# A change to a kernel

A Trainium2 kernel in Tile. Each change is traced through the code before it is run; then its result is given, and at the end why.

## The inputs

From the reference program:

~~~python
D_MODEL = 1024
BATCH = 1
SEQ = 512
DEPTH = 1
SSM_GROUP = 16
SSM_WIDTH = D_MODEL // 2
SSM_GROUPS = SSM_WIDTH // SSM_GROUP
SSM_STATE = 64
CONV_WIDTH = D_MODEL
CONV_K = 3
D_FF = 4 * D_MODEL
NORM_EPS = 1e-6
DT_MIN = 1e-3
DT_MAX = 1e-1
SPLIT_SIZES = (SSM_WIDTH, CONV_WIDTH, CONV_WIDTH, CONV_WIDTH, D_MODEL, D_MODEL)
IN_COLS = sum(SPLIT_SIZES)
SPLIT_POINTS = tuple(int(v) for v in np.cumsum(SPLIT_SIZES)[:-1])
CTX_LEN = 256
GRID_W = 64
MIX_W = D_MODEL
F_W = MIX_W // 2
F_GROUPS = 4
F_GROUP_W = F_W // F_GROUPS
DN_W = MIX_W - F_W
DN_HEADS = 4
DK = DN_W // DN_HEADS
DV = DN_W // DN_HEADS
QK_W = DN_HEADS * DK
V_W = DN_HEADS * DV
CONV_CH = 2 * QK_W + V_W
W_IN = F_W + CONV_CH + V_W + 4 * DN_HEADS
CHUNK = 64
N_GROUPS = 4
EXPERTS_PER_GROUP = 8
N_EXPERTS = N_GROUPS * EXPERTS_PER_GROUP
TOP_K = 2
D_EXPERT = D_MODEL // 2
MOE_BLOCK = 128
EPS = 1e-6
_drawn_inputs = setup_inputs
def setup_inputs(seed=0):
    out = dict(first_inputs(seed))
    for name, value in second_inputs(seed + 1).items():
        if name != "x":
            out[name + "_2"] = value
    return out
def setup_inputs(seed=0):
    import zlib
    import numpy as np
    out = dict(_drawn_inputs(seed))
    spreads = {}
    factors = {'lam_re': 64.0,
     'lam_im': 30.208,
     'log_dt': 28.752,
     'ssm_b_re': 39.779,
     'ssm_b_im': 31.544,
     'ssm_c_re': 38.712,
     'ssm_c_im': 40.552,
     'conv_b': 4.546,
     'norm_mlp_g': 2.725,
     'ctx_2': 5.347,
     'c_ctx_2': 8.0,
     'b_mod_2': 4.131,
     'norm1_g_2': 7.313,
     'onorm_g_2': 8.0,
     'norm2_g_2': 4.418,
     'b_group_2': 8.0,
     'b_router_2': 25.938,
     'final_g_2': 8.456}
    for name, (base, spread) in spreads.items():
        noise = np.random.default_rng([zlib.crc32(name.encode()), seed]).standard_normal(out[name].shape)
        drawn = base * np.exp(spread * noise) if base else spread * noise
        out[name] = __import__('jax').numpy.asarray(drawn.astype(out[name].dtype))
    for name, factor in factors.items():
        out[name] = (out[name] * factor).astype(out[name].dtype)
    return out
~~~

## The kernel

This version passes the check below. Parts that the changes do not touch are left out, as marked.

~~~python
import math
import numpy as np
from contextlib import ExitStack
import concourse.bass as bass
from concourse import mybir
F32 = mybir.dt.float32
F32R = mybir.dt.float32r
BF16 = mybir.dt.bfloat16
I32 = mybir.dt.int32
AF = mybir.ActivationFunctionType
ALU = mybir.AluOpType
PSUM = bass.MemoryType.PSUM
P = 128
D = 1024
T = 512
KD = D // P
MAGIC = 1.5 * 2.0 ** 23
FILL = 1
# ... lines 19 to 25 stand in the diff
def consts_np():
    f32 = np.float32
    p = np.arange(P)
    q = p % 64
    j64 = np.arange(64)
    j32 = np.arange(32)
    parts = {}
    parts["ident"] = np.eye(P)
    same = (p[:, None] // 64) == (p[None, :] // 64)
# ... lines 35 to 46 left out
    parts["iota"] = np.tile(np.arange(T), (P, 1))
    parts["tok"] = np.stack([p + P * t - T for t in range(4)], 1)
    out, off, cols = {}, {}, 0
    for k, v in parts.items():
        off[k] = (cols, v.shape[1])
        cols += v.shape[1]
    out["c_pack"] = np.concatenate([v.astype(f32) for v in parts.values()], 1)
    def cs(num, den):
        a = 2 * np.pi * ((num % den).astype(np.float64)) / den
        return np.cos(a).astype(f32), np.sin(a).astype(f32)
    c, s = cs(p[:, None] * p[None, :], P)
# ... lines 58 to 60 left out
    for par in range(2):
        c, s = cs(t[:, None] * (2 * t[None, :] + par), T)
# ... lines 63 to 68 left out
class Kern:
    def __init__(self, tc, es, ins):
        self.tc, self.nc, self.es, self.ins = tc, tc.nc, es, ins
# ... lines 72 to 77 left out
    def pool(self, name, bufs=1, space=None, es=None, **kw):
        es = es or self.es
        if space is None:
            return es.enter_context(self.tc.tile_pool(name=name, bufs=bufs, **kw))
        return es.enter_context(self.tc.tile_pool(name=name, bufs=bufs, space=space, **kw))
# ... lines 83 to 93 left out
    def weights(self, w, r0, kt, c0, cols):
# ... lines 95 to 98 left out
        for c in range(0, cols, P):
            H = self.wp.tile([P, 8, P], F32R, tag="wh", bufs=2, name=self.nm("wh"))
            L = self.wp.tile([P, 8, P], F32R, tag="wl", bufs=2, name=self.nm("wl"))
            nc.scalar.copy(H[:, :kt], W[:, :kt, c:c + P])
            self.lsub.tensor_sub(L[:, :kt], W[:, :kt, c:c + P], f(H[:, :kt]))
            yield H, L
    def acc3(self, ps, H, L, aH, aL, kt, sl=slice(None)):
# ... lines 106 to 111 left out
    def dense(self, w, aH, aL, consume, c0, ncols, r0=0, kt=8, fill=0):
        m = 0
        for c in range(c0, c0 + ncols, 256):
            for H, L in self.weights(w, r0, kt, c, 256):
                ps = self.pp.tile([P, T], F32, tag="acc", bufs=3, name=self.nm("acc"))
# ... lines 117 to 120 left out
    def split(self, src, H, L):
        self.nc.scalar.copy(H, src)
        self.nc.vector.tensor_sub(L, src, f(H))
    def rsqrt(self, out, v, w, q, scale, eps):
        V = self.nc.vector
        V.tensor_scalar(w, v, scale, eps, op0=ALU.mult, op1=ALU.add)
# ... lines 127 to 131 left out
    def sums(self, out, sq, nt):
        for t in range(nt):
            self.nc.tensor.matmul(out[:, t:t + 1], sq[:, t * P:(t + 1) * P], self.ones[:, 0:1], start=True, stop=True,
                                  skip_group_check=True)
    def spread(self, ps, r, nt):
        nc = self.nc
        pt = self.pp.tile([P, T], F32, tag="tp", bufs=1, name=self.nm("tp"))
        nc.tensor.transpose(pt[:nt, :P], r, self.ident)
        rt = self.cp.tile([4, P], F32, tag="rt", bufs=2, name=self.nm("rt"))
        nc.vector.tensor_copy(rt[:nt], pt[:nt, :P])
        for t in range(nt):
            nc.tensor.matmul(ps[:, t * P:(t + 1) * P], self.ident[:nt, t:t + 1].broadcast_to([nt, P]), rt[:nt],
                             start=True, stop=True, skip_group_check=True)
    def small4(self, n=4):
        return [self.cp.tile([P, n], F32, tag=f"sm{n}{i}", bufs=2, name=self.nm("sm")) for i in range(3)]
    def exp_small(self, pool, out, x, shape, tag):
        nc = self.nc
        k = pool.tile(shape, F32, tag=tag + "k", name=self.nm("ek"))
        r = pool.tile(shape, F32, tag=tag + "r", name=self.nm("er"))
        x0 = pool.tile(shape, F32, tag=tag + "x", name=self.nm("ex"))
        ki = pool.tile(shape, I32, tag=tag + "i", name=self.nm("ei"))
# ... lines 153 to 170 left out
    def setup(self):
# ... lines 172 to 175 left out
        self.es.enter_context(self.wes)
        self.wp = self.pool("wts", es=self.wes, side="right")
        self.pp = self.pool("ps", space=PSUM, es=self.ppes)
        self.lsub = nc.vector
        pk = self.cp.tile([P, ins["c_pack"].shape[1]], F32, name="pk")
        nc.scalar.dma_start(pk, ins["c_pack"])
        self.c = {k: pk[:, o:o + n] for k, (o, n) in COFF.items()}
        self.ident = self.c["ident"]
# ... lines 184 to 186 left out
        tp = self.pool("setup", es=tes)
        rows = [("b_in", 44), ("norm_mix_g", 8), ("conv_b", 8), ("conv_w", 24), ("norm_mlp_g", 8),
# ... lines 189 to 194 left out
        for name, n in rows:
            a = ins[name]
            while len(a.shape) > 2:
                a = a[0]
            if len(a.shape) == 2:
# ... lines 200 to 210 left out
        pt = self.pp.tile([P, T], F32, tag="tp", bufs=1, name=self.nm("tp"))
# ... lines 212 to 215 left out
    def transpose(self, out, in_, eng=None):
        nc = self.nc
        pt = self.pp.tile([P, T], F32, tag="tp", bufs=1, name=self.nm("tp"))
        nc.tensor.transpose(pt[:, :P], in_, self.ident)
        (eng or nc.vector).tensor_copy(out, pt[:, :P])
    def load_rows(self, ap, tag, pool=None):
        xt = (pool or self.ap_).tile([P, 4, D], F32, tag=tag, name=self.nm("xt"))
# ... lines 223 to 227 left out
            pt = self.pp.tile([P, T], F32, tag="acc", bufs=3, name=self.nm("acc"))
# ... lines 229 to 231 left out
    def load_x(self, ap):
        nc = self.nc
        ss, rr, rw, rq = (self.cp.tile([P, 4], F32, name="x" + n) for n in ("ss", "rr", "rw", "rq"))
        xt = self.load_rows(ap, "D")
        for t in range(4):
            sq = self.a2.tile([P, D], F32, tag="F", name=f"sq{t}")
# ... lines 238 to 248 left out
    def s5_prep(self, kp, sp):
# ... lines 250 to 256 left out
        for g2 in range(2):
            src = ins["log_dt"][0].rearrange("(j g) -> g j", g=2)[g2:g2 + 1, :]
            nc.scalar.dma_start(ldt[64 * g2:64 * g2 + 64, :], src.to_broadcast([64, 16]))
        V = nc.vector
# ... lines 261 to 265 left out
        V.tensor_scalar(k, k, MAGIC, None, op0=ALU.subtract)
# ... lines 267 to 273 left out
        V.tensor_scalar(q, r, 0.25, None, op0=ALU.mult)
# ... lines 275 to 279 left out
        V.scalar_tensor_tensor(s4, s4, 1.0, q, op0=ALU.add, op1=ALU.mult)
# ... lines 281 to 285 left out
        V.tensor_scalar(c4, c4, 1.0, None, op0=ALU.add)
# ... lines 287 to 316 left out
        V.tensor_tensor(fa, abB, f(ph).unsqueeze(2).broadcast_to(FS), op=ALU.mult)
        V.tensor_scalar(fb, fa, MAGIC, MAGIC, op0=ALU.add, op1=ALU.subtract)
        V.tensor_sub(fa, fa, fb)
        V.tensor_tensor(fb, abB, pl.unsqueeze(2).broadcast_to(FS), op=ALU.mult)
# ... lines 321 to 357 left out
    def s5(self, sp, u, zH, zL):
        nc = self.nc
        V, G = nc.vector, nc.gpsimd
        S = [P, T]
        def t(tag, bufs=1):
            return sp.tile(S, F32, tag=tag, bufs=bufs, name=self.nm(tag))
        st = {}
        for j in range(16):
# ... lines 366 to 372 left out
            sn, cs = t("sn", 2), t("cs", 2)
# ... lines 374 to 419 left out
    def block1(self):
        nc, ins = self.nc, self.ins
        V, A = nc.vector, nc.scalar
        B = [P, KD, T]
# ... lines 424 to 435 left out
        es = ExitStack()
# ... lines 437 to 448 left out
        cH = ap_.tile(B, F32R, tag="D", name="cH")
        cL = ap_.tile(B, F32R, tag="E", name="cL")
        cw, cb = self.v["conv_w"], self.v["conv_b"]
# ... lines 452 to 478 left out
        yb = a2.tile(B, F32, tag="F", name="yb")
# ... lines 480 to 502 left out
        mH = ap_.tile(B, F32R, tag="D", name="mH")
# ... lines 504 to 514 left out
        self.hT = hT = hp.tile(B, F32, tag="hT", name="hT")
        self.sqa = hp.tile([P, T], F32, tag="sq", bufs=3, name="sqa")
        self.sqb = hp.tile([P, T], F32, tag="sq", bufs=3, name="sqb")
# ... lines 518 to 520 left out
        sq = self.sqa
# ... lines 522 to 541 left out
            fH = ap_.tile(B, F32R, tag="D", name=self.nm("fH"))
# ... lines 543 to 550 left out
                ps = self.pp.tile([P, T], F32, tag="acc", bufs=3, name=self.nm("acc"))
# ... lines 552 to 604 left out
    def mod(self):
        nc, ins = self.nc, self.ins
        with ExitStack() as es:
# ... lines 608 to 624 left out
            for n in range(3):
                ps = self.pp.tile([P, T], F32, tag="q", bufs=4, name=self.nm("mod"))
                for k in range(8):
                    Wf = mp.tile([P, 2048], F32, tag="wm", bufs=2, name=self.nm("wm"))
                    nc.gpsimd.dma_start(Wf, w[k * P:(k + 1) * P, n * 2048:(n + 1) * 2048])
                    for a in range(4):
                        nc.tensor.matmul(ps[32 * a:32 * a + 32, :], cT[:, k, :], Wf[:, a * 512:(a + 1) * 512],
                                         start=(k == 0), stop=(k == 7), tile_position=(0, 32 * a),
                                         skip_group_check=True)
                    if k % 2:
                        yield
                rows = mp.tile([P, 512], F32, tag="rows", bufs=1, name=self.nm("rows"))
# ... lines 637 to 650 left out
        V, A = nc.vector, nc.scalar
        S = [P, nt, 8]
        n = nt * P
        ps = self.pp.tile([P, T], F32, tag="acc", bufs=3, name=self.nm("acc"))
# ... lines 655 to 657 left out
        pt = self.pp.tile([P, T], F32, tag="tp", bufs=1, name=self.nm("tp"))
# ... lines 659 to 661 left out
        def t_(n):
            return dp.tile(S, F32, tag=n, name=self.nm(n))
# ... lines 664 to 669 left out
        A.activation(e, e, AF.Ln, bias=1.0)
        V.scalar_tensor_tensor(g, gx, 0.0, e, op0=ALU.max, op1=ALU.add)
        V.tensor_tensor(g, g, self.ea.unsqueeze(1).broadcast_to(S), op=ALU.mult)
        V.tensor_scalar(g, g, -1.0, None, op0=ALU.mult)
        return beta, g
    def delta(self, dp, nt, kT, k_tok, v_tok, beta, g, qT, Sb, fresh, E, oT):
        nc = self.nc
        V, A, M = nc.vector, nc.scalar, nc.tensor
        n = nt * P
        HT = 4 * nt
# ... lines 680 to 682 left out
        def t_(tag, shape, dt=F32, bufs=1):
            return dp.tile(shape, dt, tag=tag, bufs=bufs, name=self.nm(tag))
# ... lines 685 to 688 left out
        ps = q_("gc")
        for d in range(2):
            o = ps[:, :nt * 8].rearrange("p (t c) -> p t c", c=8)[:, :, 4 * d:4 * d + 4]
            M.matmul(o, c["triF" if d == 0 else "triB"], g[:, :, 4 * d:4 * d + 4], start=True, stop=True,
                     skip_group_check=True)
# ... lines 694 to 698 left out
        V.tensor_tensor(egl, gl_ps, gc, op=ALU.subtract)
# ... lines 700 to 703 left out
        pt = self.pp.tile([P, T], F32, tag="tp", bufs=1, name=self.nm("tp"))
# ... lines 705 to 729 left out
        A.activation(Zf, Zf, AF.Exp, scale=-1.0)
# ... lines 731 to 767 left out
        NI = 2 * HT
# ... lines 769 to 785 left out
        for i in range(31):
            S_ = [P, 31 - i, i + 1]
# ... lines 788 to 796 left out
        D = {0: x1[:, :HT], 1: x2[:, HT:NI]}
# ... lines 798 to 805 left out
        for step in range(2):
            res = [q_("cp") for _ in range(nb2)]
            for i in range(NI):
                d, a = divmod(i, HT)
                for par in range(2):
                    src = slice(64 * par + 32 * (1 - d), 64 * par + 32 * (1 - d) + 32)
                    dst = slice(64 * par + 32 * d, 64 * par + 32 * d + 32)
                    b, o = divmod(i * 32, 512)
                    if step == 0:
                        lhs, rhs, rows = m[src, d, a, 32 * d:32 * d + 32], Dt[d][src, a], src
                    else:
                        lhs, rhs, rows = D[d][dst, a], Pq[d][dst, a], dst
# ... lines 818 to 853 left out
        if qT is not None:
            it = Zv
# ... lines 856 to 873 left out
        for r in range(nch):
            fc = {0: r, 1: nch - 1 - r}
            es = esr[:, r]
# ... lines 877 to 914 left out
            if qT is not None:
                po = q_("o")
                at = [divmod(fc[d], 2) for d in range(2)]
# ... lines 918 to 940 left out
        ps = self.pp.tile([P, T], F32, tag="tp", bufs=1, name=self.nm("tp"))
# ... lines 942 to 944 left out
        pt = self.pp.tile([P, T], F32, tag="q", bufs=4, name=self.nm("pt"))
# ... lines 946 to 949 left out
        pt = self.pp.tile([P, T], F32, tag="tp", bufs=1, name=self.nm("tp"))
# ... lines 951 to 955 left out
        pt = self.pp.tile([P, T], F32, tag="tp", bufs=1, name=self.nm("tp"))
# ... lines 957 to 959 left out
    def ctx_path(self, xp):
        nc, ins = self.nc, self.ins
        V, A = nc.vector, nc.scalar
# ... lines 963 to 972 left out
        ss, rr, rw, rq = (gp.tile([P, 2], F32, name="c" + n) for n in ("ss", "rr", "rw", "rq"))
        for t in range(2):
            sq = xp.tile([P, D], F32, tag="csq", name=self.nm("csq"))
# ... lines 976 to 996 left out
        for p_ in pads:
# ... lines 998 to 1003 left out
            ps = self.pp.tile([P, T], F32, tag="acc", bufs=3, name=self.nm("acc"))
# ... lines 1005 to 1029 left out
    def x_path(self):
        nc, ins = self.nc, self.ins
        V, A, M, Q = nc.vector, nc.scalar, nc.tensor, nc.gpsimd
        B = [P, KD, T]
        nt = 4
        hT, hp = self.hT, self.hp
# ... lines 1036 to 1043 left out
            return hp.tile([P, T], F32, tag="sq", bufs=3, name=self.nm("y"))
        def acc_():
            return self.pp.tile([P, T], F32, tag="acc", bufs=3, name=self.nm("acc"))
# ... lines 1047 to 1050 left out
        ps = acc_()
# ... lines 1052 to 1064 left out
        for k in range(KD):
            y = y_()
            V.tensor_mul(y, hT[:, k], pb)
            A.activation(y, y, AF.Identity, scale=G[:, k:k + 1], bias=mx[:, k:k + 1])
            self.split(y, xH[:, k], xL[:, k])
        des = ExitStack()
        dp = self.pool("dl", es=des)
# ... lines 1072 to 1079 left out
        def conv(tile_i, ps, out):
            nt_ = PET[tile_i // 4]
            pad = pads[tile_i % 2]
            A.copy(pad[:, 1:9, 1:65], ps.rearrange("p (a b) -> p a b", b=64))
# ... lines 1084 to 1088 left out
            for n in range(nt_):
                A.activation(dg[:, n], self.ident, AF.Copy, scale=cols[n])
# ... lines 1091 to 1096 left out
        def behind(i, end):
            last = []
            def take(m, ps):
                y = y_()
                conv(i + m, ps, y)
                if last:
                    end(*last.pop())
                last.append((m, y))
                if m == 3:
                    end(*last.pop())
# ... lines 1107 to 1111 left out
        def end_q(m, y):
            A.activation(qT[:, m], y, AF.Silu)
            A.activation(y, qT[:, m], AF.Square)
# ... lines 1115 to 1121 left out
        self.rsqrt(r1, e_, *self.small4()[1:], 1.0 / D, 1e-6)
        pb = self.pp.tile([P, T], F32, tag="q", bufs=4, name=self.nm("bc"))
        self.spread(pb, r1, nt)
        for k in range(KD):
            V.scalar_tensor_tensor(hT[:, k], hT[:, k], gF[:, k:k + 1], pb, op0=ALU.mult, op1=ALU.mult)
        nc.scalar.dma_start(x2d, hT)
        E = hp.tile([P, 8, T], F32, tag="hT", name="E")
        late, Sb = {}, [self.S0]
        def oT_():
            late["o"] = dp.tile([P, 4, T], F32, tag="qT", name="oT")
            Sb.append(dp.tile([P, 8, P], F32, tag="pad0", name="S1"))
# ... lines 1133 to 1149 left out
        c1 = hp.tile([P, 2, 256], F32R, tag="sq", bufs=3, name="dft1")
# ... lines 1151 to 1158 left out
        self.dense(w, xH, xL, lambda m, ps: A.copy(fT[:, m], ps), 0, 512)
# ... lines 1160 to 1166 left out
        for m in range(4):
# ... lines 1168 to 1172 left out
            for b in range(2):
                p1 = acc_()
                for i in range(2):
                    sl = slice((2 * b + i) * P, (2 * b + i + 1) * P)
# ... lines 1177 to 1181 left out
                A.copy(FH[:, 2 * b:2 * b + 2], pv)
                V.tensor_sub(FL[:, 2 * b:2 * b + 2], pv, f(FH[:, 2 * b:2 * b + 2]))
            p2 = acc_()
            for par in range(2):
                o = p2[:, 256 * par:256 * par + 256]
                k = 0
                for tau in range(2):
                    for cs in range(2):
                        fh = FH[:, 2 * par + tau, cs * P:(cs + 1) * P]
                        fl = FL[:, 2 * par + tau, cs * P:(cs + 1) * P]
                        M.matmul(o, fh, d2H[:, tau, par, cs], start=(k == 0), stop=False)
                        M.matmul(o, fh, d2L[:, tau, par, cs], start=False, stop=False)
                        M.matmul(o, fl, d2H[:, tau, par, cs], start=False, stop=(k == 3))
# ... lines 1195 to 1198 left out
            A.activation(hv, pv, AF.Copy, scale=1.0 / 256)
# ... lines 1200 to 1204 left out
        self.dense(ins["w_out_2"][0], mF, mFl, take_1, 0, D, kt=4)
# ... lines 1206 to 1208 left out
        on = self.v["onorm_g_2"]
        r, w_, q_ = self.small4(16)
        for t in range(nt):
            sq = y_()
            A.activation(sq, o_tok[:, t], AF.Square)
            V.tensor_reduce(w_[:, 4 * t:4 * t + 4], sq.rearrange("p (h e) -> p h e", h=4), axis=mybir.AxisListType.X,
# ... lines 1215 to 1218 left out
        for t in range(nt):
            o4 = o_tok[:, t].rearrange("p (h e) -> p h e", h=4)
            V.tensor_tensor(o4, o4, r[:, 4 * t:4 * t + 4].unsqueeze(2).broadcast_to([P, 4, P]), op=ALU.mult)
        for h in range(4):
            pt = self.pp.tile([P, T], F32, tag="q", bufs=4, name=self.nm("ot"))
            for t in range(nt):
                M.transpose(pt[:, t * P:(t + 1) * P], o_tok[:, t, h * P:(h + 1) * P], self.ident)
            V.scalar_tensor_tensor(zd[:, h], pt, on[:, 0:1], zd[:, h], op0=ALU.mult, op1=ALU.mult)
            self.split(zd[:, h], mO[:, h], mOl[:, h])
        des.close()
        self.rp = rp = self.pool("rt")
        self.wr = rp.tile([P, 8, 36], F32, name="wr")
        self.br = rp.tile([P, 36], F32, name="br")
        for nm_, o, n in (("group", 0, 4), ("router", 4, 32)):
# ... lines 1233 to 1239 stand in the diff
        self.sh2 = mx[:, 24:32]
        V.tensor_scalar(G2, mx[:, 32:40], 1.0, None, op0=ALU.add)
        V.tensor_mul(G2, G2, self.v["norm2_g_2"])
        ps = self.pp.tile([P, T], F32, tag="tp", bufs=1, name=self.nm("tp"))
        for k in range(KD):
            M.matmul(ps[:, :36], mx[:, 24 + k:25 + k].broadcast_to([P, P]), self.wr[:, k], start=(k == 0), stop=(k == KD - 1))
        V.tensor_add(self.br, self.br, ps[:, :36])
        V.tensor_tensor(self.wr, self.wr, G2.unsqueeze(2).broadcast_to([P, 8, 36]), op=ALU.mult)
        lt_ps = self.pp.tile([P, T], F32, tag="q", bufs=4, name="lt")
        def take_2(m, ps):
            V.scalar_tensor_tensor(hs[m], ps, mx[:, 16 + m:17 + m], h3[:, m], op0=ALU.mult, op1=ALU.add)
            if m == 0:
                A.activation(sq, hs[m], AF.Square)
            else:
                s = y_()
                A.activation(s, hs[m], AF.Square)
                V.tensor_add(sq, sq, s)
            for h in range(2):
                M.matmul(lt_ps[64 * h:64 * h + 36, :256], self.wr[:, m], hs[m][:, 256 * h:256 * h + 256], start=(m == 0),
                         stop=(m == KD - 1), tile_position=(0, 64 * h), skip_group_check=True)
            if m % 4 == 3:
                for t in range(4):
                    ps = self.pp.tile([P, T], F32, tag="q", bufs=4, name=self.nm("x3"))
                    for k in range(4):
                        M.transpose(ps[:, k * P:(k + 1) * P], hs[m - 3 + k][:, t * P:(t + 1) * P], self.ident)
                    A.copy(self.acc[:, t, P * (m - 3):P * (m + 1)], ps)
        self.dense(ins["w_out_2"][0], mO, mOl, take_2, 0, D, r0=512, kt=4)
        ps = acc_()
# ... lines 1268 to 1274 stand in the diff
        nc, ins = self.nc, self.ins
        V, A, M = nc.vector, nc.scalar, nc.tensor
        rp = self.rp
        self.rank = rp.tile([P, 4, 32], F32, name="rank")
        self.vals = vals = rp.tile([P, 4, 16, 6], F32R, name="vals")
        self.toks = rp.tile([P, 4, 2], F32R, name="toks")
        self.extra = rp.tile([1, 33], I32, name="extra")
        self.both = rp.tile([1, 16], I32, name="both")
        self.xmd = self.dr.tile([T + 1, D], F32, name="xmd")
        es = ExitStack()
        self.ew.append(self.pool("ewb", reuse_waits="tile"))
        self.lp = self.pool("lists")
        xp = self.pool("rtmp", es=es, side="right")
        one, tri = xp.tile([P, P], BF16, name="oneb"), xp.tile([P, P], BF16, name="trib")
        V.tensor_copy(one, self.ones)
        V.tensor_copy(tri, self.c["triS"])
        lt = xp.tile([36, T], F32, name="lts")
        for h in range(2):
            A.copy(lt[:, 256 * h:256 * h + 256], lt_ps[64 * h:64 * h + 36, :256])
        lg_ps = self.pp.tile([P, T], F32, tag="tp", bufs=1, name="lg")
        for t in range(4):
# ... lines 1296 to 1305 stand in the diff
        cnt = [0]
        def t_(*shape, dt=F32):
            cnt[0] += 1
            return xp.tile([P, *shape], dt, name=f"rt{cnt[0]}")
        L = t_(4, 36)
        V.tensor_tensor(L, lg_ps[:, :144].rearrange("p (t c) -> p t c", c=36),
                        r2.unsqueeze(2).broadcast_to([P, 4, 36]), op=ALU.mult)
        V.tensor_tensor(L, L, self.br.unsqueeze(1).broadcast_to([P, 4, 36]), op=ALU.add)
        X = mybir.AxisListType.X
        iota = self.c["iota"]
        def bc(a, n):
            return a.unsqueeze(2).broadcast_to([P, 4, n])
        def first_max(a, n):
            m, q, pm, oh = t_(4), t_(4, n), t_(4), t_(4, n)
            V.tensor_reduce(m, a, axis=X, op=ALU.max)
            V.tensor_tensor(q, a, bc(m, n), op=ALU.is_equal)
            V.scalar_tensor_tensor(q, q, -100.0, iota[:, :n].unsqueeze(1).broadcast_to([P, 4, n]),
                                   op0=ALU.mult, op1=ALU.add)
            V.tensor_reduce(pm, q, axis=X, op=ALU.min)
            V.tensor_tensor(oh, q, bc(pm, n), op=ALU.is_equal)
            return m, oh
# ... lines 1327 to 1334 left out
        def pick(e, oh, n):
            q, s = t_(4, n), t_(4)
            V.tensor_mul(q, e, oh)
# ... lines 1338 to 1343 left out
        ogB = og.unsqueeze(3).broadcast_to(S4)
# ... lines 1345 to 1353 left out
        def spread(a, b):
            V.tensor_tensor(a.rearrange("p t (g e) -> p t g e", g=4), ogB, b.unsqueeze(2).broadcast_to(S4), op=ALU.mult)
        V.tensor_add(oh12, o1, o2)
        spread(mk, oh12)
        V.tensor_copy(self.toks, self.c["tok"].unsqueeze(2).broadcast_to([P, 4, 2]))
        V.tensor_copy(vals[:, :, :, 0:2], self.c["tok"].unsqueeze(2).unsqueeze(3).broadcast_to([P, 4, 16, 2]))
        rk = self.pp.tile([P, T], F32, tag="q", bufs=4, name="rk")
        M.matmul(rk[:, :128], tri, mk, start=True, stop=False, skip_group_check=True)
        for n in (3, 2, 1):
            M.matmul(rk[:, 32 * (4 - n):128], one, mk[:, :n], start=False, stop=(n == 1), skip_group_check=True)
        for t in range(4):
            M.matmul(rk[0:1, 128:160], one[:, 0:1], mk[:, t], start=(t == 0), stop=(t == 3), skip_group_check=True)
        V.scalar_tensor_tensor(self.rank, rk[:, :128].rearrange("p (t e) -> p t e", e=32), 1.0, mk,
                               op0=ALU.add, op1=ALU.mult)
        V.tensor_scalar(self.rank, self.rank, -1.0, None, op0=ALU.add)
        ov, q = t_(32)[0:1], t_(1)[0:1]
        V.tensor_scalar(ov, rk[0:1, 128:160], 1.0 / 32, -2.0 + 0.5 - 1.0 / 64, op0=ALU.mult, op1=ALU.add)
        V.tensor_scalar(ov, ov, MAGIC, MAGIC, op0=ALU.add, op1=ALU.subtract)
        V.tensor_scalar(ov, ov, 0.0, None, op0=ALU.max)
        V.tensor_copy(self.extra[:, :32], ov)
        V.tensor_reduce(q, ov, axis=X, op=ALU.max)
        V.tensor_copy(self.extra[:, 32:33], q)
        o4 = ov.rearrange("p (a c b) -> p b a c", a=2, c=2)
        V.tensor_tensor(self.both.rearrange("p (b a) -> p b a", a=2), o4[:, :, :, 0], o4[:, :, :, 1], op=ALU.add)
# ... lines 1378 to 1387 left out
        V.tensor_tensor(w12, o1, bc(p1, 8), op=ALU.mult)
        V.tensor_tensor(e2, o2, bc(p2, 8), op=ALU.mult)
# ... lines 1390 to 1392 left out
        v4 = vals.rearrange("p t (b a) v -> p t a b v", a=2)
# ... lines 1394 to 1398 left out
        es.close()
    def moe(self, out):
        nc, ins, tc = self.nc, self.ins, self.tc
        V, A, M = nc.vector, nc.scalar, nc.tensor
        X = mybir.AxisListType.X
        mp = self.pool("moe", reuse_waits="tile")
        pp = self.pool("mps", space=PSUM)
        acc = self.acc
        wg, wu, wd = (ins[f"w_{n}_2"][0] for n in ("gate", "up", "down"))
# ... lines 1408 to 1416 stand in the diff
            return pp.tile([P, 512], F32, tag=tag, bufs=bufs, name=self.nm(tag))
        def expert(i):
            return i % 4 * 8 + i // 4
        def load(i):
            e = expert(i)
            ts = []
            for w, k0, n in ((wu, 0, 4), (wg, 0, 4), (wu, 4, 4), (wg, 4, 4), (wd, 0, 2), (wd, 2, 2)):
                c = self.chunk % NW
                self.chunk += 1
                tl = self.ew[c >= NA].tile([P, 2048], F32, tag=f"ew{c}", name=self.nm("ew"))
                if UNGATED < self.chunk <= NW:
                    A.copy(tl[0:1, 0:1], go)
                nc.sync.dma_start(tl.rearrange("p (k c) -> p k c", k=n),
                                  w[e, k0 * P:(k0 + n) * P].rearrange("(k p) c -> p k c", p=P))
                ts.append(tl.rearrange("p (k c) -> p k c", k=n))
            return ts
        def onehot(p):
            oh = t_("oh", [P, 4, P], F32R, 2, self.lp)
            V.tensor_tensor(oh.rearrange("p t (e s) -> p t e s", e=2),
                            iota[:, :64].unsqueeze(1).unsqueeze(1).broadcast_to([P, 4, 2, 64]),
                            ranks(p).unsqueeze(3).broadcast_to([P, 4, 2, 64]),
                            op=ALU.is_equal)
            return oh
        def per_slot(oh, v):
            pw = p_("cb", 3)
            for t in range(4):
                M.matmul(pw[:, :v.shape[-1]], oh[:, t], v[:, t], start=(t == 0), stop=(t == 3))
            return pw
        def gather(out_, idx):
            nc.gpsimd.indirect_dma_start(
                out=out_, out_offset=None, in_=self.xmd,
                in_offset=bass.IndirectOffsetOnAxis(ap=idx, axis=0))
        def index(pw, tag):
            idx = t_("idx" + tag, [P, 1], I32, 2, self.lp)
            V.tensor_scalar(idx, pw[:, 0:1], float(T), None, op0=ALU.add)
            return idx
        def listed(pw, n, tag):
            w = t_("wv" + tag, [P, 2, 2], F32, 4)
            V.tensor_scalar(w[:, :, 0], pw[:, 0:1].broadcast_to([P, 2]), float(T), None, op0=ALU.add)
            V.tensor_reduce(w[:, :, 1], pw[:, 2:6].rearrange("p (e v) -> p e v", e=2), axis=X, op=ALU.add)
# ... lines 1457 to 1460 left out
        def fetch(p, oh):
            pw = per_slot(oh, self.vals[:, :, p])
            gather(xt, index(pw, ""))
            return listed(pw, 64, "")
        def columns():
            for hf in range(2):
                ps = p_("xt", 2)
                for k in range(4):
                    kk = 4 * hf + k
                    M.transpose(ps[:, k * P:(k + 1) * P], xt[:, kk * P:(kk + 1) * P], self.ident)
                for k in range(4):
# ... lines 1472 to 1478 stand in the diff
                    M.matmul(gu[64 * j:64 * j + 64], xs[:, k, s0:s0 + 64], ws[2 * (k // 4) + j][:, k % 4],
                             start=(k == 0), stop=(k == 7), tile_position=(0, 64 * j), skip_group_check=True)
            A.activation(sg, gu[64:], AF.Silu)
            V.tensor_mul(hid, gu[:64], sg)
        def hidden():
            pt = p_("tr", 1)
            for q in range(4):
                M.transpose(pt[:, q * 64:(q + 1) * 64], hid[:, q * P:(q + 1) * P], self.ident[:64, :64])
# ... lines 1487 to 1506 stand in the diff
            for j in js:
                cs = slice(512 * j, 512 * j + 512)
# ... lines 1509 to 1558 stand in the diff
            for q in range(4):
# ... lines 1560 to 1612 stand in the diff
        with tc.high_priority():
            ohs = [onehot(p) for p in range(2)]
            pw = per_slot(ohs[0], self.toks)
            gather(xt, index(pw, ""))
            go = t_("go", [1, 1])
            A.copy(go, xt[0:1, 0:1])
        wv = [listed(per_slot(ohs[0], self.vals[:, :, 0]), 64, "")]
        nc.scalar.dma_start(m5[:64], self.mod5[:, :512].to_broadcast([64, 512]))
        nc.scalar.dma_start(m5[64:], self.mod5[:, 512:].to_broadcast([64, 512]))
# ... lines 1622 to 1630 stand in the diff
        nx = length(0, engines=engs)
        for i in range(32):
            p, h = divmod(i, 2)
            if h == 0 and p + 2 < 16:
# ... lines 1635 to 1642 stand in the diff
                    combine(prev, (0,))
                hT = hidden()
                if prev:
# ... lines 1646 to 1683 stand in the diff
            (nc.sync, nc.scalar)[t % 2].dma_start(out[t * P:(t + 1) * P, :], acc[:, t])
    def run(self, out):
        self.ppes = ExitStack()
        self.es.enter_context(self.ppes)
        self.dr = self.pool("dram", space=bass.MemoryType.DRAM)
        self.mod5 = self.dr.tile([1, D], F32, name="mod5")
        self.setup()
        self.block1()
        self.x_path()
# ... lines 1693 to 1699 left out
_OUT = (1, T, D)
def build(tc, ins, out):
    with ExitStack() as es:
        Kern(tc, es, ins).run(out)
def kernel(**inputs):
# ... lines 1705 to 1711 left out
    for name, a in data.items():
        arrays[f"in_{name}_dram"] = a
        ins[name] = nc.dram_tensor(f"in_{name}_dram", a.shape, mybir.dt.from_np(a.dtype), kind="ExternalInput").ap()
# ... lines 1715 to 1719 left out
~~~

## The check

Each version is built for the chip and then run in the instruction-level simulator with its race detector on. The run must end, and the outputs must be finite and agree with the reference within bounds. A version can fail by a data race, a semaphore race, a deadlock, NaN or inf, wrong values, a read of memory that it has not written, or a refusal by the build. The simulator fills memory that was never written with NaN and refuses most reads of bytes that still belong to an earlier tile. Tile gives a tile its slot at its first write; tiles of one tag take their slots in the order in which the code first writes them, while other ready work may be reordered; a deadlock over slots is found when the kernel is built.

## Change 1, to the kernel above

~~~diff
--- before.py
+++ after.py
@@ -19,7 +19,7 @@
 NW = 15
 NA = 4
 UNGATED = 9
-INLINE = 3
+INLINE = 2
 PET = (1, 2, 2)
 def f(t):
     return t.bitcast(F32)
@@ -1233,7 +1233,7 @@
             nc.gpsimd.dma_start(self.wr[:, :, o:o + n], ins[f"w_{nm_}_2"][0].rearrange("(k p) c -> p k c", p=P))
             nc.gpsimd.dma_start(self.br[:, o:o + n], ins[f"b_{nm_}_2"].to_broadcast([P, n]))
         hs = [t[:, k] for t in (rp.tile([P, 4, T], F32, tag=f"h3{i}", name=f"h3s{i}") for i in "ab") for k in range(4)]
-        sq = rp.tile([P, T], F32, tag="rows", name="sqo")
+        sq = rp.tile([P, T], F32, tag="rows0", name="sqo")
         self.acc = rp.tile([P, 4, D], F32, name="x3")
         self.ew = [self.pool("ewa", reuse_waits="tile")]
         G2 = self.G2 = self.cp.tile([P, 8], F32, name="gm")
@@ -1268,7 +1268,7 @@
         self.sums(ps, sq, nt)
         r, w_, q_ = self.small4()
         self.rsqrt(r, ps[:, :4], w_, q_, 1.0 / D, 1e-6)
-        self.rows = rp.tile([P, 4, D], F32, tag="rows", name="rows")
+        self.rows = [rp.tile([P, D], F32, tag=f"rows{t}", name=f"rows{t}") for t in range(4)]
         self.wes.close()
         self.route(lt_ps, r)
     def route(self, lt_ps, r2):
@@ -1296,10 +1296,10 @@
             M.transpose(lg_ps[:, 36 * t:36 * t + 36], lt[:, t * P:(t + 1) * P], self.ident[:36, :36])
         for t in range(4):
             if t % 2:
-                nc.gpsimd.tensor_scalar(self.rows[:, t], self.acc[:, t], r2[:, t:t + 1], None, op0=ALU.mult)
+                nc.gpsimd.tensor_scalar(self.rows[t], self.acc[:, t], r2[:, t:t + 1], None, op0=ALU.mult)
             else:
-                A.activation(self.rows[:, t], self.acc[:, t], AF.Copy, scale=r2[:, t:t + 1])
-            nc.scalar.dma_start(self.xmd[t * P:(t + 1) * P, :], self.rows[:, t])
+                A.activation(self.rows[t], self.acc[:, t], AF.Copy, scale=r2[:, t:t + 1])
+            nc.scalar.dma_start(self.xmd[t * P:(t + 1) * P, :], self.rows[t])
         zr = xp.tile([1, D], F32, name="zr")
         nc.gpsimd.memset(zr, 0.0)
         nc.scalar.dma_start(self.xmd[T:T + 1, :], zr)
@@ -1408,9 +1408,9 @@
         iota = self.c["iota"]
         r1 = self.rp.tile([P, 4, 512], F32, tag="h3a", name="moe1")
         yr = self.rp.tile([P, 2, D], F32R, tag="h3b", name="moey")
-        r2 = self.rp.tile([P, 4, D], F32, tag="rows", name="moe2")
+        xt, xs, xt1 = (self.rp.tile([P, D], F32, tag=f"rows{t}", name=f"moe2{t}") for t in range(3))
+        xs = xs.rearrange("p (k s) -> p k s", k=8)
         m5, y, sg, hid = r1[:, 0], r1[:, 1], r1[:64, 2], r1[:64, 3]
-        xt, xs, xt1, xt2 = r2[:, 0], r2[:, 1].rearrange("p (k s) -> p k s", k=8), r2[:, 2], r2[:, 3]
         def t_(tag, shape, dt=F32, bufs=1, pool=mp):
             return pool.tile(shape, dt, tag=tag, bufs=bufs, name=self.nm(tag))
         def p_(tag, bufs):
@@ -1472,7 +1472,7 @@
                     kk = 4 * hf + k
                     A.activation(xs[:, kk], ps[:, k * P:(k + 1) * P], AF.Identity, scale=self.G2[:, kk:kk + 1],
                                  bias=self.sh2[:, kk:kk + 1])
-        def gate_up(ws, s0):
+        def gate_up(ws, xs, s0):
             gu = p_("gu", 1)
             for k in range(8):
                 for j in range(2):
@@ -1487,20 +1487,19 @@
             hT = t_("hT", [P, 4, 64])
             V.tensor_copy(hT, pt[:, :256].rearrange("p (k s) -> p k s", k=4))
             return hT
-        def down(ws, hT, wsl, idf, i):
+        def down(ws, hT, wsl, idf, yy, tag=""):
             dn = p_("dn", 1)
             for q in range(4):
                 for j in range(2):
                     M.matmul(dn[64 * j:64 * j + 64], hT[:, q], ws[4 + q // 2][:, q % 2, 512 * j:512 * j + 512],
                              start=(q == 0), stop=(q == 3), tile_position=(0, 64 * j), skip_group_check=True)
             V.scalar_tensor_tensor(y, dn, wsl, m5, op0=ALU.mult, op1=ALU.mult)
-            yy = yr[:, i]
             for j in range(2):
                 cs = slice(512 * j, 512 * j + 512)
                 a, b = slice(64 * j, 64 * j + 64), slice(64 - 64 * j, P - 64 * j)
                 A.copy(yy[a, cs], y[a])
                 V.tensor_sub(yy[b, cs], y[a], f(yy[a, cs]))
-            oT = t_("oT", [P, T], F32R, 2)
+            oT = t_("oT" + tag, [P, T], F32R, 1 if tag else 2)
             V.tensor_scalar(oT, iota, idf, None, op0=ALU.is_equal)
             return oT, yy
         def combine(es, js):
@@ -1509,50 +1508,45 @@
                 for t in range(4):
                     ps = p_("cb", 3)
                     for n, (oT, yy) in enumerate(es):
-                        M.matmul(ps, oT[:, t * P:(t + 1) * P], yy[:, cs], start=(n == 0), stop=(n == 1))
+                        M.matmul(ps, oT[:, t * P:(t + 1) * P], yy[:, cs], start=(n == 0), stop=(n == len(es) - 1))
                     V.tensor_add(acc[:, t, cs], acc[:, t, cs], ps)
-        def places(rank, o, tag):
-            oh = t_("oh" + tag, [P, 4, P], F32R)
-            n = rank.shape[2]
-            rk = t_("rk" + tag, [P, 4, n])
+        def places(rank, o, n, tag):
+            oh = t_("ohb", [P, 4, P], F32R)
+            ne = rank.shape[2]
+            rk = t_("rk" + tag, [P, 4, ne])
             V.tensor_scalar(rk, rank, -float(o), None, op0=ALU.add)
-            it = iota[:, :32].unsqueeze(1).unsqueeze(1)
-            if n == 2:
-                for r in range(2):
-                    V.tensor_tensor(oh[:, :, 64 * r:64 * r + 64].rearrange("p t (e s) -> p t e s", e=2),
-                                    it.broadcast_to([P, 4, 2, 32]), rk.unsqueeze(3).broadcast_to([P, 4, 2, 32]),
-                                    op=ALU.is_equal)
-            else:
-                V.tensor_tensor(oh.rearrange("p t (r s) -> p t r s", r=4), it.broadcast_to([P, 4, 4, 32]),
-                                rk.unsqueeze(2).broadcast_to([P, 4, 4, 32]), op=ALU.is_equal)
+            S_ = [P, 4, ne, n]
+            for r in range(0, P, 64):
+                V.tensor_tensor(oh[:, :, r:r + 64].rearrange("p t (e s) -> p t e s", e=ne),
+                                iota[:, :n].unsqueeze(1).unsqueeze(1).broadcast_to(S_),
+                                rk.unsqueeze(3).broadcast_to(S_), op=ALU.is_equal)
             return oh
         def ranks(p):
             return self.rank[:, :, expert(2 * p):expert(2 * p) + 9:8]
-        def block(ws, w, xt1, r, mid=None):
-            ps = p_("tr", 1)
+        def prepare(r, tag):
+            ps = p_("xt", 2)
             for k in range(8):
-                M.transpose(ps[:, 32 * k:32 * k + 32], xt1[r:r + 32, k * P:k * P + P], self.ident[r:r + 32, r:r + 32])
-            xb = t_("xb", [P, 8, 32])
-            S_ = [P, 8, 32]
-            V.tensor_tensor(xb, ps[:, :256].rearrange("p (k s) -> p k s", k=8), self.G2.unsqueeze(2).broadcast_to(S_),
-                            op=ALU.mult)
+                M.transpose(ps[:, 64 * k:64 * k + 64], xt1[r:r + 64, k * P:k * P + P], self.ident[r:r + 64, r:r + 64])
+            xb = t_("xb" + tag, [P, 8, 64])
+            S_ = [P, 8, 64]
+            V.tensor_tensor(xb, ps.rearrange("p (k s) -> p k s", k=8), self.G2.unsqueeze(2).broadcast_to(S_), op=ALU.mult)
             V.tensor_tensor(xb, xb, self.sh2.unsqueeze(2).broadcast_to(S_), op=ALU.add)
-            ob = t_("ob", [P, T], F32R)
-            V.tensor_scalar(ob, iota, w[:, 0:1], None, op0=ALU.is_equal)
+            return xb
+        def block(ws, w, xb, h, mid):
             gu = p_("dn", 1)
             for k in range(8):
                 for o in range(4):
                     j, c = divmod(o, 2)
-                    M.matmul(gu[32 * o:32 * o + 32, :256], xb[:, k], ws[2 * (k // 4) + j][:, k % 4, 256 * c:256 * c + 256],
+                    M.matmul(gu[32 * o:32 * o + 32, :256], xb[:, k, 32 * h:32 * h + 32],
+                             ws[2 * (k // 4) + j][:, k % 4, 256 * c:256 * c + 256],
                              start=(k == 0), stop=(k == 7), tile_position=(0, 32 * o), skip_group_check=True)
-            sb, hb = t_("sb", [64, 256]), t_("hb", [64, 256])
+            sb, hb = (t_(n, [P, 256])[:64] for n in ("sb", "hb"))
             A.activation(sb, gu[64:, :256], AF.Silu)
             V.tensor_mul(hb, gu[:64, :256], sb)
-            if mid:
-                mid()
+            mid()
             pt = p_("tr", 1)
-            for h in range(2):
-                M.transpose(pt[:, h * 64:h * 64 + 64], hb[:, h * P:h * P + P], self.ident[:64, :64])
+            for c in range(2):
+                M.transpose(pt[:, c * 64:c * 64 + 64], hb[:, c * P:c * P + P], self.ident[:64, :64])
             hT = t_("hTb", [P, 4, 32])
             V.tensor_copy(hT.rearrange("p (c h) s -> p h c s", h=2), pt[:, :P].rearrange("p (h c s) -> p h c s", h=2, c=2))
             dn = p_("dn", 1)
@@ -1560,53 +1554,54 @@
                 for o in range(4):
                     M.matmul(dn[32 * o:32 * o + 32, :256], hT[:, q], ws[4 + q // 2][:, q % 2, 256 * o:256 * o + 256],
                              start=(q == 0), stop=(q == 3), tile_position=(0, 32 * o), skip_group_check=True)
-            yb = t_("yb", [P, 256])
+            yb, yH = t_("sb", [P, 256]), t_("hb", [P, 256], F32R)
             V.scalar_tensor_tensor(yb, dn[:, :256], w[:, 1:2], m5b, op0=ALU.mult, op1=ALU.mult)
-            pss = []
+            A.copy(yH, yb)
             for o in range(4):
-                cs = slice(256 * o, 256 * o + 256)
-                a, b = slice(32 * o, 32 * o + 32), slice((32 * o + 32) % P, (32 * o + 32) % P + 32)
-                A.copy(yyb[a, cs], yb[a])
-                V.tensor_sub(yyb[b, cs], yb[a], f(yyb[a, cs]))
-                if o % 2 == 0:
-                    pss = [p_("cb", 3) if (o // 2 * 4 + t) % 5 < 3 else p_("xt", 2) for t in range(4)]
-                for t in range(4):
-                    M.matmul(pss[t][:, 256 * (o % 2):256 * (o % 2) + 256], ob[:, t * P:(t + 1) * P], yyb[:, cs],
-                             start=True, stop=True, skip_group_check=True)
-                    if o % 2:
-                        a = acc[:, t, 256 * o - 256:256 * o + 256]
-                        V.tensor_add(a, a, pss[t])
+                cs, a = slice(256 * o, 256 * o + 256), slice(32 * o, 32 * o + 32)
+                A.copy(yyb[32 * h:32 * h + 32, cs], yb[a])
+                V.tensor_sub(yyb[64 + 32 * h:96 + 32 * h, cs], yb[a], f(yH[a]))
         def more(p):
-            pw = per_slot(places(ranks(p), 64, "1"), self.vals[:, :, p])
+            pw = per_slot(places(ranks(p), 64, 32, "1"), self.vals[:, :, p])
             idx, w = index(pw, "1"), listed(pw, 32, "1")
-            r = p % 2 * 64
-            nx = nc.values_load(self.both[0:1, p:p + 1], engines=[mybir.EngineType.Pool], min_val=0, max_val=28)
+            at = t_("at", [P, 1], bufs=3)
+            V.tensor_scalar(at, pw[:, 0:1], float(T), None, op0=ALU.add)
+            nx = nc.values_load(self.both[0:1, p:p + 1], min_val=0, max_val=28,
+                                engines=[mybir.EngineType.Pool, mybir.EngineType.PE, mybir.EngineType.DVE])
             with tc.If(nx > 0):
-                gather(xt1[r:r + 64], idx[:64])
-            return w
-        def further(i, rank, o, r):
-            pw = per_slot(places(rank, o, "2"), self.vals[:, :, i // 2])
-            gather(xt2[r:r + 32], index(pw, "2")[:32])
+                gather(xt1[:64], idx[:64])
+            return w, at, nx
+        def both(p, at, nx):
+            with tc.If(nx > 0):
+                ob = t_("oTb", [P, T], F32R)
+                V.tensor_scalar(ob, iota, at, None, op0=ALU.is_equal)
+                combine([(ob, yyb)], range(2))
+        def further(i, rank, o):
+            pw = per_slot(places(rank, o, 64, "2"), self.vals[:, :, i // 2])
+            gather(xt1[64:], index(pw, "2")[:64])
             w = t_("wv2", [P, 2], bufs=2)
             V.tensor_scalar(w[:, 0:1], pw[:, 0:1], float(T), None, op0=ALU.add)
             c = 2 + 2 * (i % 2)
             V.tensor_reduce(w[:, 1:2], pw[:, c:c + 2], axis=X, op=ALU.add)
-            return w, xt2, r
+            return w
+        def wide(ws, w):
+            gate_up(ws, prepare(64, "2"), 0)
+            combine([down(ws, hidden(), w[:, 1:2], w[:, 0:1], yx, "b")], range(2))
         def length(i, **kw):
             e = expert(i)
             return nc.values_load(self.extra[0:1, e:e + 1], min_val=0, max_val=14, **kw)
-        def longer(i, ws, nx, w):
+        def longer(i, ws, nx, w, xb):
             e = expert(i)
-            now = w[:, i % 2], xt1, i % 4 * 32
+            then = []
+            def ahead():
+                with tc.If(nx > 1):
+                    then.append(further(i, self.rank[:, :, e:e + 1], 96))
             with ExitStack() as ies:
+                ies.enter_context(tc.If(nx > 0))
+                block(ws, w[:, i % 2], xb, i % 2, ahead)
                 for b in range(INLINE):
-                    ies.enter_context(tc.If(nx > b))
-                    then = []
-                    def mid():
-                        if b + 1 < INLINE:
-                            then.extend(further(i, self.rank[:, :, e:e + 1], 64 + 32 * (b + 1), b % 4 * 32))
-                    block(ws, *now, mid)
-                    now = then
+                    ies.enter_context(tc.If(nx > 1 + 2 * b))
+                    wide(ws, then[0] if b == 0 else further(i, self.rank[:, :, e:e + 1], 96 + 64 * b))
         engs = [mybir.EngineType.PE, mybir.EngineType.DVE, mybir.EngineType.Activation, mybir.EngineType.Pool]
         mes = ExitStack()
         mes.enter_context(tc.manual_schedule(engines={mybir.EngineType.PE}))
@@ -1622,9 +1617,10 @@
         m5b = t_("m5b", [P, 256])
         for o in range(4):
             nc.scalar.dma_start(m5b[32 * o:32 * o + 32], self.mod5[:, 256 * o:256 * o + 256].to_broadcast([32, 256]))
-        yyb = t_("yyb", [P, D], F32R)
+        yyb, yx = t_("yyb", [P, D], F32R), t_("rows3", [P, D], F32R, pool=self.rp)
         for j in range(2):
             V.tensor_scalar(yyb[:, 512 * j:512 * j + 512], iota, 0.0, None, op0=ALU.mult)
+            nc.gpsimd.tensor_scalar(xt1[:, 512 * j:512 * j + 512], iota, 0.0, None, op0=ALU.mult)
         columns()
         wv.append(fetch(1, ohs[1]))
         pair, prev = [], None
@@ -1635,8 +1631,10 @@
                 oh = onehot(p + 2)
             ws = load(i)
             if i:
-                longer(i, ws, nx, firsts)
-            gate_up(ws, 64 * h)
+                longer(i, ws, nx, firsts[0], xb)
+                if h:
+                    both(p, *firsts[1:])
+            gate_up(ws, xs, 64 * h)
             nx0, nx = nx, length(i + 1, engines=engs) if i < 31 else None
             if h == 0:
                 if prev:
@@ -1646,38 +1644,41 @@
                     combine(prev, (1,))
                 if i == 0:
                     firsts = more(0)
+                    xb = prepare(0, "")
                 if p < 15:
                     nexts = more(p + 1)
             else:
                 if p < 15:
                     columns()
+                    xb = prepare(0, "")
                 hT = hidden()
                 if p < 14:
                     wv.append(fetch(p + 2, oh))
-            pair.append(down(ws, hT, wv[p][:, h, 1:2], wv[p][:, h, 0:1], h))
+            pair.append(down(ws, hT, wv[p][:, h, 1:2], wv[p][:, h, 0:1], yr[:, h]))
             if i == 0:
-                longer(0, ws, nx0, firsts)
+                longer(0, ws, nx0, firsts[0], xb)
             if h:
                 firsts = nexts
                 prev, pair = pair, []
         mes.close()
+        last = 1 + 2 * INLINE
         most = nc.values_load(self.extra[0:1, 32:33], min_val=0, max_val=14)
-        with tc.If(most > INLINE):
+        with tc.If(most > last):
             for i in range(32):
                 nx = length(i)
-                with tc.If(nx > INLINE):
+                with tc.If(nx > last):
                     ws = load(i)
                     rc = t_("rc", [P, 4, 1])
-                    V.tensor_scalar(rc, self.rank[:, :, expert(i):expert(i) + 1], -32.0 * (INLINE + 1), None, op0=ALU.add)
-                    with tc.For_i(INLINE, nx, 1):
-                        V.tensor_scalar(rc, rc, -32.0, None, op0=ALU.add)
-                        block(ws, *further(i, rc, 0, 0))
+                    V.tensor_scalar(rc, self.rank[:, :, expert(i):expert(i) + 1], -32.0 * last, None, op0=ALU.add)
+                    with tc.For_i(last, nx, 2):
+                        V.tensor_scalar(rc, rc, -64.0, None, op0=ALU.add)
+                        wide(ws, further(i, rc, 0))
         combine(prev, range(2))
         fg = xt1
         nc.scalar.dma_start(fg, ins["final_g_2"].rearrange("(a d) -> a d", a=1).to_broadcast([P, D]))
         ss, rr, rw, rq = (mp.tile([P, 4], F32, name="f" + n) for n in ("ss", "rr", "rw", "rq"))
         for t in range(4):
-            A.activation(xt2, acc[:, t], AF.Square, accum_out=ss[:, t:t + 1])
+            A.activation(xt, acc[:, t], AF.Square, accum_out=ss[:, t:t + 1])
         self.rsqrt(rr, ss, rw, rq, 1.0 / D, 1e-6)
         for t in range(4):
             V.scalar_tensor_tensor(acc[:, t], acc[:, t], rr[:, t:t + 1], fg, op0=ALU.mult, op1=ALU.mult)
~~~

### Trace

1. Hunks in order.
 - `INLINE` 3→2.
 - `rows` [P,4,D] becomes four [P,D] tiles, tags `rows0`..`rows3`; `sqo` moves to `rows0`. The route writes and DMAs use `self.rows[t]`.
 - moe: `xt`, `xs`, `xt1` take `rows0..2`; `xt2` goes.
 - `gate_up` takes `xs`; `down` takes `yy` and a tag; `combine` stops at `len(es) - 1`.
 - `places` takes slot width n, tag `ohb`.
 - New `prepare` (PSUM `xt`, tags `xb`, `xb2`); `block` writes only `yyb`, with `sb`/`hb` reused for `yb`/`yH`.
 - `more` returns w, `at`, nx; new `both` and `wide`; `further` gathers into `xt1[64:]`; `longer` is restructured.
 - `yx` on `rows3`; `xt1` zeroed on Pool.
 - Main loop, tail loop with step 2, final square into `xt`.

2. Tags `rows*`. The order on `rows0` is `sqo`, `rows0`, `xt`. `sqo` is last read by `self.sums(ps, sq, nt)`, before `A.activation(self.rows[t], ...)`. `rows0` is last read by its DMA to `xmd`, and `xt` is first written by a gather from `xmd`. On `rows1` the first `columns()` writes `xs` after that DMA. No old tile is needed after its successor's first write. Each slot is 4096 bytes, 16 KiB together as before.

3. Does `xt1` hold written data everywhere? `nc.gpsimd.tensor_scalar(xt1[:, 512 * j:...], iota, 0.0, ...)` for j=0,1 writes all 128 rows and 1024 columns before `more(0)`. A gather skipped by `If(nx > 0)` leaves zeros or an older pair's finite rows. The operands are SBUF, legal on Pool. `xs` is written in full by `columns()`, since hf 0..1 and k 0..3 give kk 0..7.

4. Does `xt1[:64]` get overwritten before its `prepare`? At i=0: `more(0)`, `prepare(0)`, `more(1)`, so the second gather follows the transposes in code and Tile tracks that write after read. At i=1: `longer(1)`, `both(0)`, then `prepare(0)` for pair 1. At i=2: `longer(2)` uses pair 1's xb, and `more(2)` gathers after pair 1 was transposed. Middle, i=15 (p=7, h=1): `longer(15)` on pair 7, then xb for pair 8. At i=30 `p < 15` is false, so no `more`; at i=31 no `prepare`. Pair 15's xb came from i=29. `xb` with one slot suffices: its last reader, `longer(2p+1)`, precedes the next write.

5. Live counts of `at`: `more(p+1)` at i=2p while pair p's `at` waits for `both(p)` at i=2p+1. Two live, three slots. At i=30 `nexts` is not replaced, and after i=31 `firsts` is unused.

6. Layout of `places(ranks(p), 64, 32, "1")`: ne=2, n=32, shape [P,4,2,32], for r=0 and 64. Column r+32e+s is set where rank−64 equals s. The removed `n == 2` branch gave the same layout, so the call `listed(pw, 32, "1")` sees the same rows; its last lines are left out and unchanged. For `further`, ne=1, n=64: [P,4,1,64] fits `oh[:, :, r:r + 64]`, and rows 0..63 repeat at 64..127.

7. Does `yyb` match `ob`? Expert h has high parts at 32h..32h+31 and residues at 64+32h..95+32h. `at` on row 32e+s and on 64+32e+s names the same token, so one matmul adds both. The residue is `yb[a] - f(yH[a])`, with `A.copy(yH, yb)` and the `yyb` copy rounding the same values to F32R. Both SBUF inputs start at partition 32·o, hence one quadrant, as the Trainium skill's Vector engine page asks.

8. What if only one expert of the pair overflows? The other's rows of `yyb` are stale or zero. Its slots match no token, so pw is 0, `at` is 512, and iota ends at 511: the row of `ob` is zero. The initial `V.tensor_scalar(yyb..., 0.0)` makes the stale data finite. When `both` runs, its nx is the sum of the two extras, so it is positive whenever either block ran.

9. `sb`/`hb` reuse. The first `sb` is last read by `V.tensor_mul(hb, gu[:64, :256], sb)`; the first `hb` by the two transposes. `yb` is first written after `dn`'s matmuls, which need `hT`, which needs those transposes. No cycle arises.

10. `wide`. `prepare(64, "2")` transposes rows 64..127 with `ident[64:128, 64:128]` into eight 64-column strips: 512 fp32, one bank. `gate_up(ws, xb2, 0)` gives M=64 on two column tiles, and hid is [64,512]. `down` multiplies by `w[:, 1:2]`, valid on both halves by step 6. For j=0 `yx` columns 0..511 get high parts on rows 0..63 and residues on 64..127; for j=1 the halves swap. All of `yx` is written before `combine` reads it. With one entry, n=0 is both start and stop, so the group closes.

11. Is a tile first written inside an If a problem? `yx` takes `rows3` at its first `A.copy`, inside an If. Its predecessor's DMA is already tracked, and no later tile wants the tag. `then[0]` is written under `If(nx > 1)` and read under a sibling `If(nx > 1 + 0)`, the same register test, so the read never runs without the write. Tile generates the dependency between them; how it carries it past a closed If is not printed.

12. Engines of the conditions. `both` holds DVE and PE work only, and its nx is loaded on Pool, PE and DVE. `more`'s If holds a Pool gather. `ahead` uses DVE, PE and Pool, all in `engs`. `wide` adds Activation, also in `engs`; the tail loads on all engines. Thus no instruction sits on an engine lacking the value.

13. Coverage. `block` takes ranks 64..95 (nx>0), the wides 96..159 (nx>1) and 160..223 (nx>3), with `last`=5. In the tail rc starts at rank−160 and becomes rank−224 on the first trip, rank−288 on the second: starts 5, 7, 9 in steps of two 32-slot blocks. For nx=14 the trips are 5, 7, 9, 11, 13, ending at rank 543, beyond 511. No rank is missed or doubled. Whether `For_i` stops for an odd distance rests on the usual start-below-end meaning; its code is not printed.

14. PSUM: tags cb 3, xt 2, gu 1, tr 1, dn 1 make eight banks, unchanged. In `block` the `dn` slot holding gu is freed by the multiply before the second `dn`. PE order is the code's order; in `ahead` it needs only `cb`, whose readers are DVE operations already ready. In `wide`, gu, tr, dn and cb follow one another, each freed by DVE or ACT work that waits only on earlier PE work.

15. Space in `mp`: removed ob 2, xb 1, yb 1, oh1 and oh2 4 KiB; added oTb 2, xb 2, xb2 2, ohb 2 KiB. Equal, apart from three tiny `at` slots. `yx` replaces the fourth of `r2`. The whole total cannot be formed from the print.

16. Tail: `A.activation(xt, acc[:, t], ...)` writes a full [P,D] tile whose last transposes are past; `fg = xt1` is loaded after the last `prepare`, and Tile tracks it.

17. Weighing: no fault found. The riskiest new access is `prepare(0)` on conditionally gathered rows, closed by the Pool zeroing line and the index 512 of empty slots. Residual risk lies in builder handling of tiles first written inside an If and in the step-2 dynamic loop. The forecast is a pass.

Verdict before the run: it passes the check (chance of passing: 76 in 100).

### Result

The version passed the check.

## Why change 1 passed

A near version deadlocked:

~~~text
DeadlockException: Deadlock detected!
Tile rows3_1490_10291 (needed by I-10309, InstTensorCopy from kernel.py::1500) is waiting for a slot of tag 'rows3' of pool 'rt' (bufs=1); all of that tag's slots are held by rows3_1476_10206.
If the tiles on a line above must be live at the same time, raise bufs= for their tag or give some of them another tag.
  line 1722, in kernel: with tile.TileContext(nc) as tc:
~~~

From that version to this one (the hunks that bear on the fault; 4 others are left out):

~~~diff
--- before.py
+++ after.py
@@ -1567,9 +1567,8 @@
             at = t_("at", [P, 1], bufs=3)
             V.tensor_scalar(at, pw[:, 0:1], float(T), None, op0=ALU.add)
-            r = p % 2 * 64
             nx = nc.values_load(self.both[0:1, p:p + 1], min_val=0, max_val=28,
                                 engines=[mybir.EngineType.Pool, mybir.EngineType.PE, mybir.EngineType.DVE])
             with tc.If(nx > 0):
-                gather(xt1[r:r + 64], idx[:64])
+                gather(xt1[:64], idx[:64])
             return w, at, nx
         def both(p, at, nx):
@@ -1579,15 +1578,13 @@
                 combine([(ob, yyb)], range(2))
         def further(i, rank, o):
-            xt2 = t_("rows3", [P, D], pool=self.rp)
             pw = per_slot(places(rank, o, 64, "2"), self.vals[:, :, i // 2])
-            gather(xt2[:64], index(pw, "2")[:64])
+            gather(xt1[64:], index(pw, "2")[:64])
             w = t_("wv2", [P, 2], bufs=2)
             V.tensor_scalar(w[:, 0:1], pw[:, 0:1], float(T), None, op0=ALU.add)
             c = 2 + 2 * (i % 2)
             V.tensor_reduce(w[:, 1:2], pw[:, c:c + 2], axis=X, op=ALU.add)
-            return w, xt2
-        def wide(ws, w, xt2):
-            gate_up(ws, prepare(xt2, 0, "2"), 0)
-            yx = t_("rows3", [P, D], F32R, pool=self.rp)
+            return w
+        def wide(ws, w):
+            gate_up(ws, prepare(64, "2"), 0)
             combine([down(ws, hidden(), w[:, 1:2], w[:, 0:1], yx, "b")], range(2))
         def length(i, **kw):
@@ -1599,5 +1596,5 @@
             def ahead():
                 with tc.If(nx > 1):
-                    then[:] = further(i, self.rank[:, :, e:e + 1], 96)
+                    then.append(further(i, self.rank[:, :, e:e + 1], 96))
             with ExitStack() as ies:
                 ies.enter_context(tc.If(nx > 0))
@@ -1605,7 +1602,5 @@
                 for b in range(INLINE):
                     ies.enter_context(tc.If(nx > 1 + 2 * b))
-                    if b:
-                        then = further(i, self.rank[:, :, e:e + 1], 96 + 64 * b)
-                    wide(ws, *then)
+                    wide(ws, then[0] if b == 0 else further(i, self.rank[:, :, e:e + 1], 96 + 64 * b))
         engs = [mybir.EngineType.PE, mybir.EngineType.DVE, mybir.EngineType.Activation, mybir.EngineType.Pool]
         mes = ExitStack()
@@ -1623,5 +1618,5 @@
         for o in range(4):
             nc.scalar.dma_start(m5b[32 * o:32 * o + 32], self.mod5[:, 256 * o:256 * o + 256].to_broadcast([32, 256]))
-        yyb = t_("yyb", [P, D], F32R)
+        yyb, yx = t_("yyb", [P, D], F32R), t_("rows3", [P, D], F32R, pool=self.rp)
         for j in range(2):
             V.tensor_scalar(yyb[:, 512 * j:512 * j + 512], iota, 0.0, None, op0=ALU.mult)
~~~

The place most likely to break is tag `rows3`, with one slot (`bufs=1`), inside the nested `tc.If` blocks. This version gives it one mixture-stage tile, `yx`, made once beside `yyb`. It holds the slot after route's `rows3` is done, and no later tile asks for it. The extra rows go to `gather(xt1[64:], ...)`, which is free because `more` now fills only `xt1[:64]`.

The near version put two short-lived tiles on that tag: `xt2` in `further` and `yx` in `wide`. The message has a `rows3` tile waiting at an InstTensorCopy on line 1500, which counts out to `A.copy(yy[a, cs], y[a])`, so the waiter is a `yx`. The holder is likely the `xt2` of the same expert's `ahead`: if names are numbered in sequence, 1476 to 1490 is 14 steps, which fits further (6 names), the rest of `block` (5), then `xt`, `xb2` and `gu`.

In code order `xt2`'s last reads, the transposes, precede that copy. But `xt2` is written under one `If(nx > 1)` and last read in a sibling `If`, where `yx` is first written. Likely its slot is freed only after that `If`, which itself waits. The single slot is the message's fact; the release point is inferred.

On a chip. No chip run of this version is shown, and a pass in the simulator leaves that open.

The trace in hindsight. The forecast was right. Step 11 decided it: "no later tile wants the tag" is the fact that separates this version from the near one. Step 17 nevertheless called `prepare(0)` the riskiest access, while the near run points to the `rows3` slot, which step 17 covered only as residual doubt.



The build accepts a tile first written inside an `If`, and `then[0]` crossing sibling blocks, without a deadlock over slots. The result does not show which extra counts ran, so whether the `then[0]` path was executed and step 13's odd `For_i` distance stay open. Step 6 rested on left-out lines of `listed`, step 13 on the usual meaning of `For_i`, and step 15 on a total that could not be formed.

To carry over. When a tile is written in one `tc.If` and last read in a sibling, check that nothing first written in that second block needs the same single slot, even if code order puts the reads first.
